# A change to a kernel

A Trainium2 kernel in Tile. Each change is traced through the code before it is run; then its result is given, and at the end why.

## The inputs

From the reference program:

~~~python
D_MODEL = 1024
BATCH = 1
SEQ = 512
DEPTH = 2
PLE_DIM = 256
HEAD_DIM = 64
SB_WIDTH = D_MODEL // 4
SB_HEADS = SB_WIDTH // HEAD_DIM
MLA_WIDTH = D_MODEL // 2
MLA_HEADS = MLA_WIDTH // HEAD_DIM
MLA_NOPE_DIM = 64
MLA_ROPE_DIM = 32
MLA_V_DIM = HEAD_DIM
MLA_Q_RANK = 384
MLA_KV_RANK = 256
CONV_WIDTH = D_MODEL // 4
CONV_K = 3
MIX_WIDTH = SB_WIDTH + MLA_WIDTH + CONV_WIDTH
IN_SIZES = (SB_WIDTH, SB_WIDTH, SB_WIDTH,
            MLA_Q_RANK, MLA_KV_RANK, MLA_ROPE_DIM,
            CONV_WIDTH, CONV_WIDTH, CONV_WIDTH)
IN_WIDTH = sum(IN_SIZES)
D_FF = 2816
Q_BLOCK = 128
ROPE_BASE = 10000.0
EPS = 1e-6
NEG_INF = -1e30
kernel_name = "hybrid_sb_mla_shortconv_macaron"
_drawn_inputs = setup_inputs
def setup_inputs(seed: int = 0) -> dict:
    key = jax.random.key(seed)
    ks = iter(jax.random.split(key, 32))
    def dense(shape, fan_in):
        return jax.random.normal(next(ks), shape, jnp.float32) * fan_in ** -0.5
    def gain(dim):
        return 1.0 + 0.05 * jax.random.normal(next(ks), (DEPTH, dim), jnp.float32)
    x = jax.random.normal(next(ks), (BATCH, SEQ, D_MODEL), jnp.float32)
    p = jax.random.normal(next(ks), (DEPTH, BATCH, SEQ, PLE_DIM), jnp.float32)
    offsets = jax.random.randint(next(ks), (BATCH, 1), 0, 1024, dtype=jnp.int32)
    positions = offsets + jnp.arange(SEQ, dtype=jnp.int32)[None, :]
    return {
        "x": x, "p": p, "positions": positions,
        "g_ffn1_pre": gain(D_MODEL),
        "w1_gate": dense((DEPTH, D_MODEL, D_FF), D_MODEL),
        "w1_up": dense((DEPTH, D_MODEL, D_FF), D_MODEL),
        "w1_down": dense((DEPTH, D_FF, D_MODEL), D_FF),
        "g_ffn1_post": gain(D_MODEL),
        "g_mix_pre": gain(D_MODEL),
        "w_in": dense((DEPTH, D_MODEL, IN_WIDTH), D_MODEL),
        "g_mla_q": gain(MLA_Q_RANK),
        "w_mla_uq": dense((DEPTH, MLA_Q_RANK, MLA_HEADS * (MLA_NOPE_DIM + MLA_ROPE_DIM)), MLA_Q_RANK),
        "g_mla_kv": gain(MLA_KV_RANK),
        "w_mla_ukv": dense((DEPTH, MLA_KV_RANK, MLA_HEADS * (MLA_NOPE_DIM + MLA_V_DIM)), MLA_KV_RANK),
        "w_conv": dense((DEPTH, CONV_K, CONV_WIDTH), CONV_K),
        "w_out": dense((DEPTH, MIX_WIDTH, D_MODEL), MIX_WIDTH),
        "g_mix_post": gain(D_MODEL),
        "g_ffn2_pre": gain(D_MODEL),
        "w2_gate": dense((DEPTH, D_MODEL, D_FF), D_MODEL),
        "w2_up": dense((DEPTH, D_MODEL, D_FF), D_MODEL),
        "w2_down": dense((DEPTH, D_FF, D_MODEL), D_FF),
        "g_ffn2_post": gain(D_MODEL),
        "g_ple_pre": gain(D_MODEL),
        "w_ple_gate": dense((DEPTH, D_MODEL, D_MODEL), D_MODEL),
        "w_ple_proj": dense((DEPTH, PLE_DIM, D_MODEL), PLE_DIM),
        "g_ple_post": gain(D_MODEL),
    }
def setup_inputs(seed=0):
    import zlib
    import numpy as np
    out = dict(_drawn_inputs(seed))
    spreads = {}
    factors = {'g_mla_q': 7.994, 'g_mla_kv': 5.278, 'g_ffn2_post': 2.95, 'g_ple_pre': 3.971}
    for name, (base, spread) in spreads.items():
        noise = np.random.default_rng([zlib.crc32(name.encode()), seed]).standard_normal(out[name].shape)
        drawn = base * np.exp(spread * noise) if base else spread * noise
        out[name] = __import__('jax').numpy.asarray(drawn.astype(out[name].dtype))
    for name, factor in factors.items():
        out[name] = (out[name] * factor).astype(out[name].dtype)
    return out
~~~

## The kernel

This version passes the check below. Parts that the changes do not touch are left out, as marked.

~~~python
import math
from contextlib import ExitStack, contextmanager, nullcontext
from types import SimpleNamespace
import numpy as np
import concourse.bass as bass
import concourse.tile as tile
from concourse import mybir
from concourse._compat import with_exitstack
F32 = mybir.dt.float32
F32R = mybir.dt.float32r
I32 = mybir.dt.int32
AF = mybir.ActivationFunctionType
ALU = mybir.AluOpType
PSUM = bass.MemoryType.PSUM
P = 128
S = 512
D = 1024
DEPTH = 2
NK = D // P
DFF = 2816
NF = DFF // P
TB = S // P
EPS = 1e-6
NEG = -(2.0**100)
HEADS = 8
WBUFS = {"raw": 4, "wh": 8, "wl": 8}
AT_DOWN = (3, 13)
AT_OUT = (9, 18)
AT_PLE = (8, 14)
AT_END = (8, 16)
FIRST = 3
ROW_AT = 5
MORE = 1
PROJ = 8
LAST_POOL = (2, 6)
DIRECT = 2
ON_FFN1 = 'vv gg vg'
ON_FFN2 = 'vv vv vv'
ON_MIX = 'vg vg vg'
ON_PLE = 'vv vg vg'
ON_IN = 'vv'
ON_VT = 'v'
ON_VAL = 'vv'
ON_PAIR = 'gv'
ON_WO1 = 'g'
ON_WO2 = 'v'
E_SPH = 'v'
E_SPL = 'v'
E_WH = 'a'
E_WL = 'g'
E_MH = 'v'
E_PTH = 'a'
E_CU = 'v'
E_CY = 'v'
E_CL = 'g'
E_ROT = 'g'
E_QH = 'a'
E_QL = 'g'
E_KH = 'a'
E_KL = 'g'
E_PART = 'a'
E_PROJ = 'a'
E_NORM = 'avvv'
FOLD = 'kq'
LAST_DOWN = 1
LAST_OUT = 8
LAST_PLE = 2
SLOTS = {"a": 20, "m": 16, "s": 35}
HID_TAGS = {"s": "m" * 8 + "a" * 10 + "s" * 4, "m": "a" * 10 + "s" * 12}
BANKS = {"z": 3, "s": 2, "v": 1, "d": 1, "f": 1}
DENSE = 'zfdszzs'
DENSE_MIX = 'fssd'
KEY_TILES = 4
MIX_ORDER = 'k0 s0 lk s1 s2 lq s3 c0 r0 p0 c1 v0 p1 m0 f4 m1 f5 r1 p2 m2 f7 f6 m3 p3 m4 m5 m6 f3 m7 f0 f2 f1'
DOWN_CHUNKS = ((0, 8), (8, 16), (16, 22))
HALVES = (slice(0, S // 2), slice(S // 2, S))
OUT_ORDER = (0, 1, 6, 7, 2, 3, 4, 5)
EARLY = (6, 4, 4, 6, 4, 4, 5, 5)
WO_ORDER = [int(s[1]) for s in MIX_ORDER.split() if s[0] == "f"], range(NK)
WO_COLS = [], []
for _cols, _order, _late in zip(WO_COLS, WO_ORDER, (0, 1)):
    _w = [8 - EARLY[m] if _late else EARLY[m] for m in _order]
    _cols += [None] * NK
    for _i, _m in enumerate(_order):
        _cols[_m] = sum(_w[:_i]), sum(_w[:_i + 1])
G_COLS = {}
# ... lines 87 to 94 left out
G_N = _n
C_ID, C_MS, C_MM, C_TRI, C_ONE, C_COL = 0, 128, 256, 384, 512, 640
C_N = 644
_TWO_PI = 2 * math.pi
def _centered(v):
    return v - _TWO_PI * round(v / _TWO_PI)
# ... lines 101 to 114 left out
def hybrid_trunk(ctx: ExitStack, tc: tile.TileContext, a: dict, out: bass.AP):
    nc = tc.nc
    V, A, T, G = nc.vector, nc.scalar, nc.tensor, nc.gpsimd
    cst = ctx.enter_context(tc.tile_pool(name="cst", bufs=1))
    wp = ctx.enter_context(tc.tile_pool(name="wp", bufs=1))
    sp = ctx.enter_context(tc.tile_pool(name="sp", bufs=1))
    tp = ctx.enter_context(tc.tile_pool(name="tp", bufs=3))
    ps = ctx.enter_context(tc.tile_pool(name="ps", bufs=1, space=PSUM))
    def slot(dt=F32, name="s", tag="s"):
        return sp.tile([P, S], dt, tag=tag, name=name, bufs=SLOTS[tag])
    def aslot(dt=F32, name="a"):
        return slot(dt, name, "a")
    turn, dense = [0], [DENSE]
    def bank(name="ps", tag=None):
        if tag is None:
            tag = dense[0][turn[0] % len(dense[0])]
            turn[0] += 1
        return ps.tile([P, S], F32, tag=tag, name=name, bufs=BANKS[tag])
    def copy(e, out, in_):
        if e == "a":
            A.copy(out=out, in_=in_)
        else:
            {"v": V, "g": G}[e].tensor_copy(out=out, in_=in_)
    def tt(e, out, in0, in1, op):
        {"v": V, "g": G}[e].tensor_tensor(out=out, in0=in0, in1=in1, op=op)
    def f(ap):
        return ap.bitcast(F32)
    def split(src, tag="s"):
        h, lo = slot(F32R, "h", tag), slot(F32R, "l", tag)
        A.copy(out=h, in_=src)
        V.tensor_tensor(out=lo, in0=src, in1=f(h), op=ALU.subtract)
        return h, lo
    A.preload_act_table_set("silu_and_others")
    gains = cst.tile([P, DEPTH, G_N], F32, name="gains")
    nc.scalar.dma_start(out=gains, in_=a["small"])
    x = [cst.tile([P, S], F32, name=f"x{k}") for k in range(NK)]
    def load_x(*ks):
        for k in ks:
            nc.sync.dma_start(out=x[k], in_=a["x"][:, k, :])
    load_x(0)
    con = cst.tile([P, 4], F32, name="con")
    ones_col = con[:, 3:4]
    ident = cst.tile([P, P], F32, name="ident")
    conr = cst.tile([P, 5 * P], F32R, name="conr")
# ... lines 159 to 163 left out
    def load_constants():
        nc.scalar.dma_start(out=con, in_=a["const"][:, C_COL:C_COL + 4])
        nc.scalar.dma_start(out=ident, in_=a["const"][:, C_ID:C_ID + P])
    def round_constants():
        tri = slot(name="tri")
        nc.scalar.dma_start(out=tri, in_=a["const"][:, C_MS:C_MS + 4 * P])
        A.copy(out=conr[:, 0:P], in_=ident)
        A.copy(out=conr[:, P:5 * P], in_=tri)
    half = cst.tile([P, DEPTH, 2, 8], F32, name="half")
    for l in range(DEPTH):
        for i, n in enumerate(("ffn1_post", "ffn2_post")):
            V.tensor_scalar(out=half[:, l, i, :], in0=gains[:, l, G_COLS[n]:G_COLS[n] + 8],
                            scalar1=0.5, scalar2=None, op0=ALU.mult)
    def gain(l, name, k):
        c = G_COLS[name] + k
        return gains[:, l, c:c + 1]
    def load_w(src, slabs, cols, on="vv"):
        per = S // cols
        return [w for k0 in range(0, slabs, per)
                for w in halves(load_raw(src[:, k0:min(k0 + per, slabs)], cols), on[k0 // per % len(on)])]
    def wtile(tag, n, cols, dt):
        t = wp.tile([P, n * cols], dt, tag=tag, name=tag, padded_shape=[P, S], bufs=WBUFS[tag])
        return t.rearrange("p (a b) -> p a b", a=n)
    def load_raw(src, cols):
        raw = wtile("raw", src.shape[1], cols, F32)
        nc.sync.dma_start(out=raw, in_=src)
        return raw
    def halves(raw, on="v"):
        _, n, cols = raw.shape
        h, lo = wtile("wh", n, cols, F32R), wtile("wl", n, cols, F32R)
        A.copy(out=h, in_=raw)
        (G if on == "g" else V).tensor_tensor(out=lo, in0=raw, in1=f(h), op=ALU.subtract)
        return [(h[:, k], lo[:, k]) for k in range(n)]
    def mm3(o, wh, wl, xh, xl, start, stop):
        T.matmul(o, wh, xh, start=start, stop=False)
        T.matmul(o, wh, xl, start=False, stop=False)
        T.matmul(o, wl, xh, start=False, stop=stop)
    def product(o, w, xs, first=True, cols=slice(0, S), tick=lambda: None, last=True):
        oc = o[:, cols]
        n = len(xs)
        for k in range(n):
            (wh, wl), (xh, xl) = w[k], xs[k]
            kw = dict(skip_group_check=True)
            T.matmul(oc, wh, xh[:, cols], start=first and k == 0, stop=False, **kw)
            T.matmul(oc, wh, xl[:, cols], start=False, stop=False, **kw)
            product.last = T.matmul(oc, wl, xh[:, cols], start=False, stop=last and k == n - 1, **kw)
            tick()
    def start():
        def load(t, c):
            m, j = divmod(t, 2)
            raw[t, c] = load_raw(a["w1_gu"][0, m, j][:, 4 * c:4 * c + 4], P)
        def part(k):
            g = gain(0, "ffn1_pre", k)
            h, lo = xs[k]
            A.activation(out=h, in_=x[k], func=AF.Copy, scale=g)
            V.scalar_tensor_tensor(out=lo, in0=x[k], scalar=g, in1=f(h), op0=ALU.mult, op1=ALU.subtract)
        xs = [(slot(F32R, "xh"), slot(F32R, "xl")) for _ in range(NK)]
        raw, w = {}, {}
        for k, tc_ in enumerate(((0, 0), (1, 0), (0, 1), (1, 1))):
            load(*tc_)
            load_x(k + 1)
        load_x(*range(5, NK))
        load_constants()
        for k, t in enumerate(((0, 0), (1, 0), (0, 1), (1, 1))):
            part(k)
            w[t] = halves(raw[t])
        for k, c in ((4, 0), (6, 1)):
            load(2, c)
            part(k)
            w[2, c] = halves(raw[2, c])
            part(k + 1)
        first = [(w[t, 0] + w[t, 1], bank()) for t in range(3)]
        for k in range(NK):
            for w_, o in first:
                product(o, w_[k:k + 1], xs[k:k + 1], k == 0, last=k == NK - 1)
        sq = Squares()
        for k in range(NK):
            sq.add(x[k])
        sq.fold()
        rt, rb = rstd(sq.parts(), D)
        return SimpleNamespace(xs=xs, rt=rt, rb=rb, first=first)
    def rsqrt_cols(o, v4, inv_d, between):
        c0, c1 = 0.703952253, 2.38924456
        a = 0.375 * c0**5
        lam = a**-2
        n = o.shape[1]
        t = lambda name, dt=F32: tp.tile([P, TB], dt, tag=name, name=name)[:, 0:n]
        v, y0, q, z, w = t("r_v"), t("r_y0", I32), t("r_q"), t("r_z"), t("r_w")
        y = f(y0)
        mul, add, sub = ALU.mult, ALU.add, ALU.subtract
        for op, kw in (
            (V.tensor_scalar, dict(out=v, in0=v4, scalar1=inv_d * lam, scalar2=EPS * lam, op0=mul, op1=add)),
            (V.tensor_scalar, dict(out=y0, in0=v.bitcast(I32), scalar1=-0.5, scalar2=float(0x5F1FFFF9 - 2**31),
                                   op0=mul, op1=add)),
            (V.tensor_tensor, dict(out=q, in0=v, in1=y, op=mul)),
            (V.tensor_tensor, dict(out=q, in0=q, in1=y, op=mul)),
            (V.scalar_tensor_tensor, dict(out=z, in0=q, scalar=c1, in1=y, op0=sub, op1=mul)),
            (V.tensor_tensor, dict(out=q, in0=v, in1=z, op=mul)),
            (V.tensor_tensor, dict(out=q, in0=q, in1=z, op=mul)),
            (V.scalar_tensor_tensor, dict(out=w, in0=q, scalar=-1.25 / (0.375 * c0**2), in1=q, op0=add, op1=mul)),
            (V.scalar_tensor_tensor, dict(out=o, in0=w, scalar=1.875 / (0.375 * c0**4), in1=z, op0=add, op1=mul)),
        ):
            op(**kw)
            between()
    class Rstd:
        def __init__(self, dim, cols=slice(0, S), tag="v"):
            self.dim, self.blocks, self.st, self.tag = dim, blocks(cols), None, tag
        def add(self, *sqs, last=False, cols=None):
            for n, sq in enumerate(sqs):
                for b in blocks(cols) if cols else self.blocks:
                    i = self.blocks.index(b)
                    start = self.st is None
                    if start:
                        self.st = bank("st", self.tag)[:, 0:len(self.blocks)]
                    T.matmul(self.st[:, i:i + 1], sq[:, b], ones_col, start=start,
                             stop=last and n == len(sqs) - 1, skip_group_check=True)
        def col(self, between=lambda: None):
            n = len(self.blocks)
            self.rt = tp.tile([P, n], F32, tag=f"rt{n}", name="rt", bufs=4)
            rsqrt_cols(self.rt, self.st, 1.0 / self.dim, between)
            return self.rt
        def row(self, out, tag):
            n = len(self.blocks)
            rb = bank("rb", tag)[:, 0:n * P]
            for b in range(n):
                T.transpose(rb[:, b * P:(b + 1) * P], self.rt[:, b:b + 1].to_broadcast([P, P]), ident)
            A.copy(out=out, in_=rb)
    def rstd(sqs, dim, tag="v"):
        r = Rstd(dim, tag=tag)
        r.add(*sqs, last=True)
        rb = slot(name="rb")
        rt = r.col()
        r.row(rb, tag)
        return rt, rb
    def blocks(cols):
        return [slice(c, c + P) for c in range(cols.start, cols.stop, P)]
    class Squares:
        def __init__(self, cols=slice(0, S), tag="s", tiles=None):
            self.cols, self.tag, self.tiles = cols, tag, tiles
            self.acc, self.last, self.n = None, None, 0
        def tile(self):
            if self.tiles is None:
                return slot(name="sq", tag=self.tag)
            return self.tiles[0 if self.n == 0 else 1 + self.n % (len(self.tiles) - 1)]
        def add(self, src):
            c, t = self.cols, self.tile()
            self.fold()
            A.activation(out=t[:, c], in_=src, func=AF.Square)
            if self.n == 0:
                self.acc = t
            else:
                self.last = t
            self.n += 1
        def fold(self):
            if self.last is not None:
                c = self.cols
                G.tensor_tensor(out=self.acc[:, c], in0=self.acc[:, c], in1=self.last[:, c], op=ALU.add)
                self.last = None
        def parts(self):
            return [t for t in (self.acc, self.last) if t is not None]
    class Entry:
        def __init__(self, l, name, update, row_b, tag):
            self.l, self.name, self.update, self.row_b = l, name, update, row_b
            self.xs = [(slot(F32R, "xh", tag), slot(F32R, "xl", tag)) for _ in range(NK)]
            self.tiles = [slot(name="sq") for _ in range(4)]
            self.sqs = [self.half(HALVES[0])]
        def half(self, c):
            sq = Squares(c, tiles=self.tiles)
            with tc.manual_schedule(engines={V.engine}):
# ... lines 333 to 346 left out
        def products(self, tiles, more=lambda: None):
            ca, cb = HALVES
            with tc.manual_schedule(engines={T.engine}):
                for k in range(NK):
                    for w, o in tiles:
                        product(o, w[k:k + 1], self.xs[k:k + 1], k == 0, ca, last=k == NK - 1)
                    if k == ROW_AT:
                        self.row_b()
            self.sqs.append(self.half(cb))
            for w, o in tiles:
                product(o, w, self.xs, False, cb)
            more()
            r = Rstd(D)
            with tc.issue_after(product.last.ins):
                for sq, c in zip(self.sqs, HALVES):
                    r.add(*sq.parts(), cols=c, last=True)
            self.rb = slot(name="rb")
            self.rt = r.col()
            r.row(self.rb, "v")
        @contextmanager
        def later(self):
            with ExitStack() as e:
                for i in self.tail:
                    e.enter_context(tc.issue_after(i))
                yield
    def finish(ys, sq, last, compute, evac, gcol, nxt, at, xtag="s"):
        rb = slot(name="rbs")
        direct = {m: slot(name="sq") for m in list(last)[-DIRECT:]}
        tiles = [slot(name="sq") for _ in range(3 if len(last) > DIRECT else 0)]
        def evacuate(m, c, o, sqh, parts):
            if m in direct:
                t = direct[m]
                evac(m, c, o)
                A.activation(out=t[:, c], in_=ys[m][:, c], func=AF.Square)
                parts.append(t)
            else:
                evac(m, c, o)
                sqh.add(ys[m][:, c])
        ca, cb = HALVES
        ra, rb_ = Rstd(D, ca), Rstd(D, cb)
        sqa, sqb = (Squares(c, tiles=tiles) for c in HALVES)
        pa, pb, steps = [], [], [0]
        sq.fold()
        for m in last:
            evacuate(m, ca, compute(m, ca), sqa, pa)
            if len(pa) == 1:
                sqa.fold()
        def tick():
            steps[0] += 1
            if steps[0] == at[0]:
                ra.add(*sq.parts(), *sqa.parts(), *pa, last=True)
                ra.col()
            elif steps[0] == at[1]:
                ra.row(rb[:, ca], None)
                rb_.add(*sq.parts())
        with tc.manual_schedule(engines={T.engine}):
            for m in last:
                o = compute(m, cb, tick)
                rb_.add(*pb[-1:])
                evacuate(m, cb, o, sqb, pb)
                if len(pb) == 1:
                    sqb.fold()
            assert steps[0] >= at[1]
            rb_.add(*sqb.parts())
        rb_.add(*pb[-1:], last=True)
        def row_b():
            rb_.row(rb[:, cb], None)
        def update(k, c):
            scale(k, c)
            add(k, c)
        def scale(k, c):
            y = ys[k][:, c]
            e = G if k % 2 or nxt is None and k in LAST_POOL else V
            e.tensor_tensor(out=y, in0=y, in1=rb[:, c], op=ALU.mult)
        def add(k, c):
            V.scalar_tensor_tensor(out=x[k][:, c], in0=ys[k][:, c], scalar=gcol(k), in1=x[k][:, c],
                                   op0=ALU.mult, op1=ALU.add)
            if nxt is None:
                nc.sync.dma_start(out=out[:, k, c], in_=x[k][:, c])
        if nxt is None:
            with tc.manual_schedule(engines={V.engine}):
                order = [k for k in range(NK) if k % 2 == 0 and k not in LAST_POOL]
# ... lines 429 to 431 left out
                todo = list(order)
                def between():
                    if todo:
                        add(todo.pop(0), ca)
                between()
                between()
                rb_.col(between)
                while todo:
                    between()
                row_b()
                for k in order:
                    update(k, cb)
            return None
        rb_.col()
        return Entry(*nxt, update, row_b, xtag)
    def ffn(l, idx, state, nxt, xtag="s", early=None):
        xs = state.xs
        hid, banks = [], {}
        order = [(m, j) for m in range(NF) for j in range(2)]
        def weights(m, j, on="vv"):
            return load_w(a[f"w{idx + 1}_gu"][l, m, j], NK, P, on)
        def activate(m):
            g1, u1 = slot(name="g1"), slot(name="u1")
            V.tensor_tensor(out=g1, in0=banks[m, 0], in1=rb, op=ALU.mult)
            A.activation(out=g1, in_=g1, func=AF.Silu)
            V.tensor_tensor(out=u1, in0=banks[m, 1], in1=rb, op=ALU.mult)
            V.tensor_tensor(out=u1, in0=g1, in1=u1, op=ALU.mult)
            hid.append(split(u1, HID_TAGS[xtag][m]))
        def one(m, j):
            w, b = weights(m, j), bank()
            product(b, w, xs)
            banks[m, j] = b
        def more():
            for t in order[FIRST:FIRST + MORE]:
                with state.later():
                    w = weights(*t)
                banks[t] = bank()
                product(banks[t], w, xs)
        done = len(order[:FIRST])
        if l == 0 and idx == 0:
            first = state.first
            round_constants()
        else:
            first = [(weights(*t, on), bank()) for t, on in zip(order[:FIRST], (ON_FFN1, ON_FFN2)[idx].split())]
            state.products(first, more)
            done += MORE
        rb = state.rb
        for t, (_, b) in zip(order, first):
            banks[t] = b
        for i, (m, j) in enumerate(order):
            if (m, j) == (2, 0) and early is not None:
                early()
            if i >= done:
                one(m, j)
            if j:
                activate(m)
        sq, ys = Squares(), {}
        def down(m):
            return [w for k0, k1 in DOWN_CHUNKS
                    for w in load_w(a[f"w{idx + 1}_down"][l, m, :, k0:k1, :], k1 - k0, P)]
        for m in range(NK - LAST_DOWN):
            o = bank()
            product(o, down(m), hid)
            ys[m] = slot(name="y")
            sq.add(o)
            V.tensor_copy(out=ys[m], in_=o)
        last = range(NK - LAST_DOWN, NK)
        w = {m: down(m) for m in last}
        def compute(m, c, tick=lambda: None):
            o = bank()
            product(o, w[m], hid, cols=c, tick=tick)
            return o
        for m in last:
            ys[m] = slot(name="y")
        def evac(m, c, o):
            V.tensor_copy(out=ys[m][:, c], in_=o[:, c])
        return finish(ys, sq, last, compute, evac, lambda k: half[:, l, idx, k:k + 1], nxt, AT_DOWN)
    def trig():
        posi = slot(I32, "posi")
        nc.scalar.dma_start(out=posi, in_=a["positions"].to_broadcast([P, S]))
        inv = con[:, 0:1]
        sign = con[:, 1:2]
        hpi = con[:, 2:3]
        M35, M23 = 1.5 * 2.0**35, 1.5 * 2.0**23
        c1 = round(_TWO_PI * 1024) / 1024
        c2 = _TWO_PI - c1
        t1, t0 = _centered(2.0**22), _centered(2.0**12)
        t1a, t0a = round(t1 * 1024) / 1024, round(t0 * 1024) / 1024
        def ts(o, i, s1, op0, s2=None, op1=ALU.bypass):
            V.tensor_scalar(out=o, in0=i, scalar1=s1, scalar2=s2, op0=op0, op1=op1)
        def fma(o, i, s, j):
            V.scalar_tensor_tensor(out=o, in0=i, scalar=s, in1=j, op0=ALU.mult, op1=ALU.add)
        ang, a1, a0, m1, m0, sm, n, r = (slot(name=q) for q in ("ang", "a1", "a0", "m1", "m0", "sm", "nn", "r"))
        V.tensor_copy(out=ang, in_=posi)
        ts(ang, ang, inv, ALU.mult)
        ts(a1, ang, M35, ALU.add, M35, ALU.subtract)
        V.tensor_tensor(out=a0, in0=ang, in1=a1, op=ALU.subtract)
        ts(m1, a1, 2.0**-22, ALU.mult, M23, ALU.add)
        ts(m1, m1, M23, ALU.subtract)
        ts(a1, a1, 2.0**-12, ALU.mult)
        fma(m0, m1, -1024.0, a1)
        ts(sm, m1, t1a, ALU.mult)
        fma(sm, m0, t0a, sm)
        V.tensor_tensor(out=n, in0=sm, in1=a0, op=ALU.add)
        ts(n, n, 1 / _TWO_PI, ALU.mult, M23, ALU.add)
        ts(n, n, M23, ALU.subtract)
        fma(r, n, -c1, sm)
        V.tensor_tensor(out=r, in0=r, in1=a0, op=ALU.add)
        fma(r, n, -c2, r)
        fma(r, m1, t1 - t1a, r)
        fma(r, m0, t0 - t0a, r)
        ts(n, r, 1 / _TWO_PI, ALU.mult, M23, ALU.add)
        ts(n, n, M23, ALU.subtract)
        fma(r, n, -c1, r)
        fma(r, n, -c2, r)
        lim = float(np.nextafter(np.float32(math.pi), np.float32(0)))
        ts(r, r, lim, ALU.min, -lim, ALU.max)
        A.activation(out=sin, in_=r, func=AF.Sin, scale=sign)
        V.scalar_tensor_tensor(out=r, in0=r, scalar=-1.0, in1=r, op0=ALU.mult, op1=ALU.max)
        A.activation(out=cos, in_=r, func=AF.Sin, scale=-1.0, bias=hpi)
    swap = [(i + 16) % 32 for i in range(32)]
    def sb_head(h, q, k, v, mix):
        pr, r0 = h // 2, 64 * (h % 2)
        rows = slice(r0, r0 + 64)
        qh, ql = q[pr]
# ... lines 557 to 561 left out
        sph, spl, wh, wl, z = [], [], [], [], []
# ... lines 563 to 586 left out
        def after(n):
            for j, _ in groups[n]:
                for j2 in range(j, TB):
                    b, c0 = where[j2]
                    w = S - j2 * P
                    lhs = ntri_r if j2 == j else nones_r
                    o = zj[j][:, (j2 - j) * P:]
                    for t in (sph, spl):
                        T.matmul(o, lhs, t[b][:, c0:c0 + w], start=False, stop=True, skip_group_check=True)
        def weights(n):
            w = widths[n]
            e, hh, ll = aslot(name="w"), aslot(F32R, "wh"), aslot(F32R, "wl")
            A.activation(out=e[:, :w], in_=z[n][:, :w], func=AF.Exp)
            copy(E_WH, hh[:, :w], e[:, :w])
            tt(E_WL, ll[:, :w], e[:, :w], f(hh[:, :w]), ALU.subtract)
            wh.append(hh)
            wl.append(ll)
# ... lines 604 to 615 left out
        pv(wh, wl, where, vh, vl, pr, rows, mix)
    def pv(wh, wl, where, vh, vl, pr, rows, mix):
        o = bank("pv", "v")
        for j in range(TB):
            bnk, c0 = where[j]
            w = S - j * P
            vc = slice(pr * P, (pr + 1) * P)
            mm3(o[:, j * P:], vh[j][:, vc], vl[j][:, vc], wh[bnk][:, c0:c0 + w], wl[bnk][:, c0:c0 + w],
                j == 0, j == TB - 1)
        mh, ml = mix
        copy(E_MH, mh[rows], o[rows])
        V.tensor_tensor(out=ml[rows], in0=o[rows], in1=f(mh[rows]), op=ALU.subtract)
    MSCALE = 96.0**-0.5
    def mla_head(q, k, vh, vl, pr, rows, mix):
        qh, ql = q
# ... lines 631 to 633 left out
        mx = tp.tile([P, TB], F32, tag="mx", name="mx")
        sm = tp.tile([P, TB], F32, tag="sm", name="sm")
# ... lines 636 to 666 left out
        where, wh, wl = {}, [], []
# ... lines 668 to 681 left out
    def mixer(l, state, nxt):
        xs = state.xs
        dense[0] = DENSE_MIX
        def in_tile(m, tag=None):
            w = load_w(a["win_f"][l, m], NK, P, ON_IN)
            o = bank("in", tag)
            product(o, w, xs)
            return o
        def scaled(o, r, name="c"):
            c = slot(name=name)
            V.tensor_tensor(out=c, in0=o, in1=r, op=ALU.mult)
            return c
# ... lines 694 to 707 left out
        first = [(load_w(a["win_f"][l, m], NK, P, on), bank("in", t))
                 for m, t, on in zip((5, 6, 7, 8)[:FIRST], "zzzf", ON_MIX.split())]
        rest = []
        def more():
            for m, t in ((5, "z"), (6, "z"), (7, "z"), (8, "f"))[FIRST:]:
                with state.later():
                    w = load_w(a["win_f"][l, m], NK, P)
                rest.append(bank("in", t))
                product(rest[-1], w, xs)
        state.products(first, more)
        rt, rb = state.rt, state.rb
# ... lines 719 to 727 left out
        for k0, k1 in ((0, 3), (3, 6), (6, 8)):
# ... lines 729 to 740 left out
        krt = tp.tile([P, TB, 32], F32, tag="krt", name="krt", bufs=1)
# ... lines 742 to 748 left out
        halves = {}
        def mix(k):
            if k not in halves:
                halves[k] = slot(F32R, "mh", "m"), slot(F32R, "ml", "m")
            return halves[k]
# ... lines 754 to 783 left out
        def latents(n):
            if n == "k":
                hs, (norms["kt"], norms["k"]) = latent((0, 1), "mla_kv")
                ckv.extend(hs)
            else:
                hs, (_, norms["q"]) = latent((2, 3, 4), "mla_q")
                cq.extend(hs)
# ... lines 791 to 806 left out
        def rotary(g):
            uqw = load_w(a["uq_r"][l, :, g], 3, P)
            o = bank("qr", "d")
            for k in range(3):
                mm3(o, *uqw[k], *cq[k], k == 0, k == 2)
            qr, qs = scaled(o, norms["q"], "qr"), slot(name="qs")
            V.stream_shuffle(out=qs, in_=qr, mask=swap)
            V.tensor_tensor(out=qr, in0=qr, in1=cos, op=ALU.mult)
            V.tensor_tensor(out=qs, in0=qs, in1=sin, op=ALU.mult)
            rope[g] = qr, qs
        heads = {}
        def project(pr):
            g, p2 = int(pr) // 2, int(pr) % 2
            rq_b, rkv_b = norms["q"], norms["k"]
            qr, qs = rope[g]
            w = load_w(a["pair"][l, pr], 5, P, ON_PAIR)
            qo = bank("qo", "d")
            for k in range(3):
                mm3(qo, *w[k], *cq[k], k == 0, k == 2)
            qs_ = []
            for j in range(2):
                rows = slice(64 * j, 64 * j + 64)
                r32 = slice(32 * (2 * p2 + j), 32 * (2 * p2 + j) + 32)
                qf, qh, ql = slot(name="qf"), slot(F32R, "qh"), slot(F32R, "ql")
                V.tensor_tensor(out=qf[0:64], in0=qo[rows], in1=rq_b[rows], op=ALU.mult)
                tt(E_ROT, qf[64:96], qr[r32], qs[r32], ALU.add)
                copy(E_QH, qh[0:96], qf[0:96])
                tt(E_QL, ql[0:96], qf[0:96], f(qh[0:96]), ALU.subtract)
                qs_.append((qh, ql))
            ko = bank("ko", "d")
            for k in range(2):
                mm3(ko, *w[3 + k], *ckv[k], k == 0, k == 1)
            for j in range(2):
                rows = slice(64 * j, 64 * j + 64)
                kf = slot(name="kf")
                V.tensor_tensor(out=kf[0:64], in0=ko[rows], in1=rkv_b[rows], op=ALU.mult)
                kh, kl = keys[(2 * pr + j) % KEY_TILES]
                copy(E_KH, kh[0:64], kf[0:64])
                tt(E_KL, kl[0:64], kf[0:64], f(kh[0:64]), ALU.subtract)
                heads[2 * pr + j] = qs_[j], (kh, kl)
        def mla(h):
            pr, j = h // 2, h % 2
            mla_head(*heads[h], *zip(*vm), pr, slice(64 * j, 64 * j + 64), mix(2 + pr))
        def sb(h):
            sb_head(h, q, kk, (vh, vl), mix(h // 2))
        part, wo = {}, {}
        def wo_slabs(m, late):
            c0, c1 = WO_COLS[late][m]
            for c in range(c0 // 4, -(-c1 // 4)):
                if (late, c) not in wo:
                    n = min(4, max(WO_COLS[late])[1] - 4 * c)
                    wo[late, c] = load_w(a[f"wo_{'ab'[late]}"][l, :, 4 * c:4 * c + n], n, P, (ON_WO1, ON_WO2)[late])
            return [wo[late, c // 4][c % 4] for c in range(c0, c1)]
        def out_first(m):
            ks = [mix(k) for k in OUT_ORDER[:EARLY[m]]]
            o = bank("wo", "f")
            product(o, wo_slabs(m, 0), ks)
            part[m] = slot(name="part")
            copy(E_PART, part[m], o)
        table = tc.keep_in_program_order(A.preload_act_table_set("natural_log_exp_and_others"))
        with tc.issue_after(table.ins):
            for step in MIX_ORDER.split():
                fn = dict(s=sb, m=mla, f=out_first, p=project, r=rotary, c=conv, l=latents, v=values, k=rotary_key)[step[0]]
                fn(int(step[1]) if step[1].isdigit() else step[1])
        sq = Squares()
        dense[0] = DENSE
# ... lines 873 to 878 left out
        last = range(NK - LAST_OUT, NK)
        w = {m: wo_slabs(m, 1) for m in last}
        ys = part
        def compute(m, c, tick=lambda: None):
            o = bank("wo")
            product(o, w[m], ks[m], cols=c, tick=tick)
            return o
        def evac(m, c, o):
            V.tensor_tensor(out=ys[m][:, c], in0=o[:, c], in1=ys[m][:, c], op=ALU.add)
        return finish(ys, sq, last, compute, evac, lambda k: gain(l, "mix_post", k), nxt, AT_OUT)
    def ple(l, state, nxt):
        xs = state.xs
        pin, proj = [], []
# ... lines 892 to 895 left out
        def project(m):
            if m % 4 == 0:
                project.w = load_w(a["ple_proj"][l, m // 4], 8, P)
            o = bank()
            product(o, project.w[m % 4 * 2:m % 4 * 2 + 2], pin)
            t = aslot(name="pp")
            copy(E_PROJ, t, o)
            proj.append(t)
        def weights(m, on="vv"):
            return load_w(a["ple_gate"][l, m], NK, P, on)
        def evac(m, c, o):
            g1, y = slot(name="g1"), ys[m][:, c]
            V.tensor_tensor(out=g1[:, c], in0=o[:, c], in1=rb[:, c], op=ALU.mult)
            A.activation(out=g1[:, c], in_=g1[:, c], func=AF.Sigmoid)
            evac.last = V.tensor_tensor(out=y, in0=proj[m][:, c], in1=g1[:, c], op=ALU.mult)
        sq, ys = Squares(), proj
        first = [(weights(m, ON_PLE.split()[m]), bank()) for m in range(FIRST)]
        state.products(first, lambda: [project(m) for m in range(PROJ)])
        rb = state.rb
# ... lines 915 to 924 left out
        last = range(NK - LAST_PLE, NK)
        w = {m: weights(m) for m in last}
        def compute(m, c, tick=lambda: None):
            o = bank()
            product(o, w[m], xs, cols=c, tick=tick)
            return o
        return finish(ys, sq, last, compute, evac, lambda k: gain(l, "ple_post", k), nxt, AT_PLE if nxt else AT_END, "m")
    cos = cst.tile([P, S], F32, name="cos")
    sin = cst.tile([P, S], F32, name="sin")
    state = start()
    for l in range(DEPTH):
        state = ffn(l, 0, state, (l, "mix_pre"), xtag="m" if l else "s", early=None if l else trig)
        state = mixer(l, state, (l, "ffn2_pre"))
        state = ffn(l, 1, state, (l, "ple_pre"))
        state = ple(l, state, (l + 1, "ffn1_pre") if l + 1 < DEPTH else None)
def _tiles(w):
    l, kk, mm = w.shape
    return w.reshape(l, kk // P, P, mm // P, P).transpose(0, 3, 2, 1, 4)
def _layout(i):
    L = DEPTH
# ... lines 945 to 963 left out
    wo = _tiles(i["w_out"])[:, :, :, list(OUT_ORDER)]
    for n, late in (("wo_a", 0), ("wo_b", 1)):
# ... lines 966 to 969 left out
    cols = [i["g_" + n].reshape(L, -1, P).transpose(2, 0, 1) for n in list(G_COLS)[:-1]]
# ... lines 971 to 974 left out
def kernel(**inputs):
# ... lines 976 to 979 left out
    aps = {
        k: nc.dram_tensor(f"in_{k}", v.shape, mybir.dt.from_np(v.dtype), kind="ExternalInput").ap()
        for k, v in arrays.items()
    }
    out = nc.dram_tensor("out", (P, NK, S), F32, kind="ExternalOutput").ap()
# ... lines 985 to 990 left out
~~~

## The check

Each version is built for the chip and then run in the instruction-level simulator with its race detector on. The run must end, and the outputs must be finite and agree with the reference within bounds. A version can fail by a data race, a semaphore race, a deadlock, NaN or inf, wrong values, a read of memory that it has not written, or a refusal by the build. The simulator fills memory that was never written with NaN and refuses most reads of bytes that still belong to an earlier tile. Tile gives a tile its slot at its first write; tiles of one tag take their slots in the order in which the code first writes them, while other ready work may be reordered; a deadlock over slots is found when the kernel is built.

## Change 1, to the kernel above

~~~diff
--- before.py
+++ after.py
@@ -23,7 +23,7 @@
 EPS = 1e-6
 NEG = -(2.0**100)
 HEADS = 8
-WBUFS = {"raw": 4, "wh": 8, "wl": 8}
+WBUFS = {"raw": 7, "wh": 6, "wl": 6, "tw": 3}
 AT_DOWN = (3, 13)
 AT_OUT = (9, 18)
 AT_PLE = (8, 14)
@@ -65,8 +65,13 @@
 LAST_DOWN = 1
 LAST_OUT = 8
 LAST_PLE = 2
-SLOTS = {"a": 20, "m": 16, "s": 35}
-HID_TAGS = {"s": "m" * 8 + "a" * 10 + "s" * 4, "m": "a" * 10 + "s" * 12}
+SLOTS = {"a": 20, "m": 16, "s": 33}
+EARLY_HID = 10
+LATE_TAGS = "m" * 8 + "s" * 4
+PLAIN = 2
+ON_FORM = {"b11": "g", "b21": "g", "b22": "g", "t1": "v", "t2": "v", "t3": "g", "t4": "v"}
+ON_T3 = "g"
+PLAIN_BANKS = "sszf"
 BANKS = {"z": 3, "s": 2, "v": 1, "d": 1, "f": 1}
 DENSE = 'zfdszzs'
 DENSE_MIX = 'fssd'
@@ -177,10 +182,10 @@
     def gain(l, name, k):
         c = G_COLS[name] + k
         return gains[:, l, c:c + 1]
-    def load_w(src, slabs, cols, on="vv"):
+    def load_w(src, slabs, cols, on="vv", tag=None):
         per = S // cols
         return [w for k0 in range(0, slabs, per)
-                for w in halves(load_raw(src[:, k0:min(k0 + per, slabs)], cols), on[k0 // per % len(on)])]
+                for w in halves(load_raw(src[:, k0:min(k0 + per, slabs)], cols), on[k0 // per % len(on)], tag)]
     def wtile(tag, n, cols, dt):
         t = wp.tile([P, n * cols], dt, tag=tag, name=tag, padded_shape=[P, S], bufs=WBUFS[tag])
         return t.rearrange("p (a b) -> p a b", a=n)
@@ -188,9 +193,12 @@
         raw = wtile("raw", src.shape[1], cols, F32)
         nc.sync.dma_start(out=raw, in_=src)
         return raw
-    def halves(raw, on="v"):
+    def halves(raw, on="v", tag=None):
         _, n, cols = raw.shape
-        h, lo = wtile("wh", n, cols, F32R), wtile("wl", n, cols, F32R)
+        if tag is None:
+            h, lo = wtile("wh", n, cols, F32R), wtile("wl", n, cols, F32R)
+        else:
+            h, lo = (slot(F32R, t, tag)[:, 0:n * cols].rearrange("p (a b) -> p a b", a=n) for t in ("wh", "wl"))
         A.copy(out=h, in_=raw)
         (G if on == "g" else V).tensor_tensor(out=lo, in0=raw, in1=f(h), op=ALU.subtract)
         return [(h[:, k], lo[:, k]) for k in range(n)]
@@ -232,7 +240,7 @@
             part(k)
             w[2, c] = halves(raw[2, c])
             part(k + 1)
-        first = [(w[t, 0] + w[t, 1], bank()) for t in range(3)]
+        first = [(w[t, 0] + w[t, 1], bank("ps", PLAIN_BANKS[t])) for t in range(3)]
         for k in range(NK):
             for w_, o in first:
                 product(o, w_[k:k + 1], xs[k:k + 1], k == 0, last=k == NK - 1)
@@ -240,9 +248,10 @@
         for k in range(NK):
             sq.add(x[k])
         sq.fold()
-        rt, rb = rstd(sq.parts(), D)
-        return SimpleNamespace(xs=xs, rt=rt, rb=rb, first=first)
-    def rsqrt_cols(o, v4, inv_d, between):
+        eps = eps_col()
+        rt, rb = rstd(sq.parts(), D, keep=eps)
+        return SimpleNamespace(xs=xs, rt=rt, rb=rb, first=first, eps=eps)
+    def rsqrt_cols(o, v4, inv_d, between, eps=None, keep=None):
         c0, c1 = 0.703952253, 2.38924456
         a = 0.375 * c0**5
         lam = a**-2
@@ -251,8 +260,12 @@
         v, y0, q, z, w = t("r_v"), t("r_y0", I32), t("r_q"), t("r_z"), t("r_w")
         y = f(y0)
         mul, add, sub = ALU.mult, ALU.add, ALU.subtract
+        if eps is None:
+            first = V.tensor_scalar, dict(out=v, in0=v4, scalar1=inv_d * lam, scalar2=EPS * lam, op0=mul, op1=add)
+        else:
+            first = V.scalar_tensor_tensor, dict(out=v, in0=v4, scalar=inv_d * lam, in1=eps, op0=mul, op1=add)
         for op, kw in (
-            (V.tensor_scalar, dict(out=v, in0=v4, scalar1=inv_d * lam, scalar2=EPS * lam, op0=mul, op1=add)),
+            first,
             (V.tensor_scalar, dict(out=y0, in0=v.bitcast(I32), scalar1=-0.5, scalar2=float(0x5F1FFFF9 - 2**31),
                                    op0=mul, op1=add)),
             (V.tensor_tensor, dict(out=q, in0=v, in1=y, op=mul)),
@@ -265,9 +278,12 @@
         ):
             op(**kw)
             between()
+        if keep is not None:
+            V.tensor_scalar(out=keep, in0=v, scalar1=EPS, scalar2=None, op0=mul)
     class Rstd:
-        def __init__(self, dim, cols=slice(0, S), tag="v"):
+        def __init__(self, dim, cols=slice(0, S), tag="v", eps=None, keep=None):
             self.dim, self.blocks, self.st, self.tag = dim, blocks(cols), None, tag
+            self.kw = dict(eps=eps if eps is None else eps[:, cols.start // P:cols.stop // P], keep=keep)
         def add(self, *sqs, last=False, cols=None):
             for n, sq in enumerate(sqs):
                 for b in blocks(cols) if cols else self.blocks:
@@ -280,7 +296,7 @@
         def col(self, between=lambda: None):
             n = len(self.blocks)
             self.rt = tp.tile([P, n], F32, tag=f"rt{n}", name="rt", bufs=4)
-            rsqrt_cols(self.rt, self.st, 1.0 / self.dim, between)
+            rsqrt_cols(self.rt, self.st, 1.0 / self.dim, between, **self.kw)
             return self.rt
         def row(self, out, tag):
             n = len(self.blocks)
@@ -288,8 +304,10 @@
             for b in range(n):
                 T.transpose(rb[:, b * P:(b + 1) * P], self.rt[:, b:b + 1].to_broadcast([P, P]), ident)
             A.copy(out=out, in_=rb)
-    def rstd(sqs, dim, tag="v"):
-        r = Rstd(dim, tag=tag)
+    def eps_col():
+        return tp.tile([P, TB], F32, tag="eps", name="eps", bufs=2)
+    def rstd(sqs, dim, tag="v", keep=None):
+        r = Rstd(dim, tag=tag, keep=keep)
         r.add(*sqs, last=True)
         rb = slot(name="rb")
         rt = r.col()
@@ -356,7 +374,8 @@
             for w, o in tiles:
                 product(o, w, self.xs, False, cb)
             more()
-            r = Rstd(D)
+            self.eps = eps_col()
+            r = Rstd(D, keep=self.eps)
             with tc.issue_after(product.last.ins):
                 for sq, c in zip(self.sqs, HALVES):
                     r.add(*sq.parts(), cols=c, last=True)
@@ -369,7 +388,7 @@
                 for i in self.tail:
                     e.enter_context(tc.issue_after(i))
                 yield
-    def finish(ys, sq, last, compute, evac, gcol, nxt, at, xtag="s"):
+    def finish(ys, sq, last, compute, evac, gcol, nxt, at, xtag="s", eps=None):
         rb = slot(name="rbs")
         direct = {m: slot(name="sq") for m in list(last)[-DIRECT:]}
         tiles = [slot(name="sq") for _ in range(3 if len(last) > DIRECT else 0)]
@@ -383,7 +402,7 @@
                 evac(m, c, o)
                 sqh.add(ys[m][:, c])
         ca, cb = HALVES
-        ra, rb_ = Rstd(D, ca), Rstd(D, cb)
+        ra, rb_ = Rstd(D, ca, eps=eps), Rstd(D, cb, eps=eps)
         sqa, sqb = (Squares(c, tiles=tiles) for c in HALVES)
         pa, pb, steps = [], [], [0]
         sq.fold()
@@ -444,47 +463,159 @@
             return None
         rb_.col()
         return Entry(*nxt, update, row_b, xtag)
+    def input_forms(l, name, xs, xtag):
+        tag = "m" if xtag == "s" else "s"
+        made = {n: [] for n in ("s1", "s2", "s3", "s4")}
+        c1, c2 = HALVES
+        def scaled_x(k, c):
+            t = aslot(name="xg").rearrange("p (a b) -> p a b", a=2)
+            for i in range(2):
+                A.activation(out=t[:, i], in_=x[k + i][:, c], func=AF.Copy, scale=gain(l, name, k + i))
+            return t.rearrange("p a b -> p (a b)")
+        def keep(n, t, on):
+            h, lo = slot(F32R, "fh", tag), slot(F32R, "fl", tag)
+            A.copy(out=h, in_=t)
+            tt(on, lo, t, f(h), ALU.subtract)
+            made[n].append((h, lo))
+        for k in (0, 2):
+            a11, a12 = scaled_x(k, c1), scaled_x(k + 4, c1)
+            a21, a22 = scaled_x(k, c2), scaled_x(k + 4, c2)
+            s1, s2 = a22, aslot(name="s2")
+            tt("g", s1, a21, a22, ALU.add)
+            tt("v", s2, a11, s1, ALU.subtract)
+            keep("s2", s2, "v")
+            tt("g", a21, a11, a21, ALU.subtract)
+            keep("s3", a21, "v")
+            keep("s1", s1, "g")
+            tt("v", a12, a12, s2, ALU.add)
+            keep("s4", a12, "v")
+        def pieces(n):
+            if n[0] == "s":
+                return [(h[:, i * 256:i * 256 + 256], lo[:, i * 256:i * 256 + 256])
+                        for h, lo in made[n] for i in range(2)]
+            c = HALVES[int(n[1]) - 1]
+            k0 = 4 * (int(n[2]) - 1)
+            return [(h[:, c], lo[:, c]) for h, lo in xs[k0:k0 + 4]]
+        return {n: pieces(n) for n in ("a11", "a12", "a22", "s1", "s2", "s3", "s4")}
+    class Unit:
+        def __init__(self, src, forms, z):
+            self.forms = forms
+            self.raw = {n: load_raw(src[j][:, k0:k0 + 4], P)
+                        for n, j, k0 in (("b11", 0, 0), ("b21", 0, 4), ("b12", 1, 0), ("b22", 1, 4))}
+            self.z = z
+            self.bank = {}
+        def form(self, n):
+            r = self.raw
+            if n == "t2":
+                r["t1"] = wtile("tw", 4, P, F32)
+                tt("v", r["t1"], r["b12"], r["b11"], ALU.subtract)
+                r["t2"] = wtile("tw", 4, P, F32)
+                tt("v", r["t2"], r["t1"], r["b22"], ALU.subtract)
+            elif n == "t3":
+                r["t3"] = r["b12"]
+                tt(ON_T3, r["t3"], r["b22"], r["b12"], ALU.subtract)
+            elif n == "t4":
+                r["t4"] = r["b21"]
+                tt("v", r["t4"], r["b21"], r["t2"], ALU.add)
+            return halves(r[n], ON_FORM[n])
+        def product(self, to, wn, xn, first):
+            w = self.form(wn)
+            if to not in self.bank:
+                self.bank[to] = bank("u" + to, {"x": "z", "y": "s", "z": self.z}[to])
+            o = self.bank[to][:, 0:256]
+            kw = dict(skip_group_check=True)
+            for k, ((wh, wl), (xh, xl)) in enumerate(zip(w, self.forms[xn])):
+                T.matmul(o, wh, xh, start=first and k == 0, stop=False, **kw)
+                T.matmul(o, wh, xl, start=False, stop=False, **kw)
+                T.matmul(o, wl, xh, start=False, stop=k == 3, **kw)
+            return o
+        def p1(self):
+            self.g, self.u = slot(name="g1"), slot(name="u1")
+            A.copy(out=self.g[:, 0:256], in_=self.product("x", "b11", "a11", True))
+        def p2(self):
+            o = self.product("z", "b21", "a12", True)
+            V.tensor_tensor(out=self.g[:, 0:256], in0=o, in1=self.g[:, 0:256], op=ALU.add)
+        def p6(self):
+            A.copy(out=self.g[:, 256:512], in_=self.product("x", "t2", "s2", False))
+        def p7(self):
+            self.o7 = self.product("y", "t3", "s3", True)
+        def p5(self):
+            u = self.u[:, 256:512]
+            A.copy(out=u, in_=self.product("x", "t1", "s1", False))
+            V.tensor_tensor(out=u, in0=self.o7, in1=u, op=ALU.add)
+        def p3(self):
+            A.copy(out=self.u[:, 0:256], in_=self.product("x", "b22", "s4", False))
+        def p4(self, rb):
+            o, g = self.product("y", "t4", "a22", False), self.g
+            V.tensor_tensor(out=g[:, 256:512], in0=o, in1=g[:, 256:512], op=ALU.add)
+            V.tensor_tensor(out=g, in0=g, in1=rb, op=ALU.mult)
+            A.activation(out=g, in_=g, func=AF.Silu)
+            V.tensor_tensor(out=g, in0=g, in1=self.u, op=ALU.mult)
+            return g
     def ffn(l, idx, state, nxt, xtag="s", early=None):
         xs = state.xs
-        hid, banks = [], {}
-        order = [(m, j) for m in range(NF) for j in range(2)]
+        hid, late, banks = [], [], {}
+        order = [(m, j) for m in range(PLAIN) for j in range(2)]
+        src = a[f"w{idx + 1}_gu"]
         def weights(m, j, on="vv"):
-            return load_w(a[f"w{idx + 1}_gu"][l, m, j], NK, P, on)
+            return load_w(src[l, m, j], NK, P, on)
+        def hidden(h):
+            if len(hid) < EARLY_HID:
+                hid.append(split(h, "a"))
+            else:
+                late.append(h)
         def activate(m):
-            g1, u1 = slot(name="g1"), slot(name="u1")
+            g1 = slot(name="g1")
             V.tensor_tensor(out=g1, in0=banks[m, 0], in1=rb, op=ALU.mult)
             A.activation(out=g1, in_=g1, func=AF.Silu)
-            V.tensor_tensor(out=u1, in0=banks[m, 1], in1=rb, op=ALU.mult)
-            V.tensor_tensor(out=u1, in0=g1, in1=u1, op=ALU.mult)
-            hid.append(split(u1, HID_TAGS[xtag][m]))
+            V.tensor_tensor(out=g1, in0=banks[m, 1], in1=g1, op=ALU.mult)
+            hidden(g1)
         def one(m, j):
-            w, b = weights(m, j), bank()
+            w, b = weights(m, j), bank("ps", PLAIN_BANKS[2 * m + j])
             product(b, w, xs)
             banks[m, j] = b
         def more():
-            for t in order[FIRST:FIRST + MORE]:
+            for i in range(FIRST, FIRST + MORE):
                 with state.later():
-                    w = weights(*t)
-                banks[t] = bank()
-                product(banks[t], w, xs)
-        done = len(order[:FIRST])
+                    w = weights(*order[i])
+                banks[order[i]] = bank("ps", PLAIN_BANKS[i])
+                product(banks[order[i]], w, xs)
         if l == 0 and idx == 0:
-            first = state.first
+            first, done = state.first, FIRST
             round_constants()
         else:
-            first = [(weights(*t, on), bank()) for t, on in zip(order[:FIRST], (ON_FFN1, ON_FFN2)[idx].split())]
+            first = [(weights(*t, on), bank("ps", b))
+                     for t, on, b in zip(order[:FIRST], (ON_FFN1, ON_FFN2)[idx].split(), PLAIN_BANKS)]
             state.products(first, more)
-            done += MORE
+            done = FIRST + MORE
         rb = state.rb
         for t, (_, b) in zip(order, first):
             banks[t] = b
-        for i, (m, j) in enumerate(order):
-            if (m, j) == (2, 0) and early is not None:
-                early()
-            if i >= done:
-                one(m, j)
-            if j:
-                activate(m)
+        for t in order[done:]:
+            one(*t)
+        forms = input_forms(l, f"ffn{idx + 1}_pre", xs, xtag)
+        for m in range(PLAIN):
+            activate(m)
+        if early is not None:
+            early()
+        prev = None
+        for m in range(PLAIN, NF + 1):
+            u = Unit(src[l, m], forms, "df"[m % 2]) if m < NF else None
+            if u:
+                u.p1()
+                u.p2()
+            if prev:
+                prev.p3()
+            if u:
+                u.p6()
+            if prev:
+                hidden(prev.p4(rb))
+            if u:
+                u.p7()
+                u.p5()
+            prev = u
+        hid += [split(h, t) for h, t in zip(late, LATE_TAGS)]
+        turn[0] += 2 * NF
         sq, ys = Squares(), {}
         def down(m):
             return [w for k0, k1 in DOWN_CHUNKS
@@ -505,7 +636,7 @@
             ys[m] = slot(name="y")
         def evac(m, c, o):
             V.tensor_copy(out=ys[m][:, c], in_=o[:, c])
-        return finish(ys, sq, last, compute, evac, lambda k: half[:, l, idx, k:k + 1], nxt, AT_DOWN)
+        return finish(ys, sq, last, compute, evac, lambda k: half[:, l, idx, k:k + 1], nxt, AT_DOWN, eps=state.eps)
     def trig():
         posi = slot(I32, "posi")
         nc.scalar.dma_start(out=posi, in_=a["positions"].to_broadcast([P, S]))
@@ -855,7 +986,7 @@
             for c in range(c0 // 4, -(-c1 // 4)):
                 if (late, c) not in wo:
                     n = min(4, max(WO_COLS[late])[1] - 4 * c)
-                    wo[late, c] = load_w(a[f"wo_{'ab'[late]}"][l, :, 4 * c:4 * c + n], n, P, (ON_WO1, ON_WO2)[late])
+                    wo[late, c] = load_w(a[f"wo_{'ab'[late]}"][l, :, 4 * c:4 * c + n], n, P, (ON_WO1, ON_WO2)[late], (None, "a")[late])
             return [wo[late, c // 4][c % 4] for c in range(c0, c1)]
         def out_first(m):
             ks = [mix(k) for k in OUT_ORDER[:EARLY[m]]]
~~~

### Trace

1. Hunks in order.
 - `WBUFS`: raw 4→7, wh and wl 8→6, new `tw` 3.
 - `SLOTS["s"]` 35→33. `HID_TAGS` is replaced by `EARLY_HID`, `LATE_TAGS`, `PLAIN`, `ON_FORM`, `ON_T3`, `PLAIN_BANKS`.
 - `load_w`/`halves` gain `tag`.
 - `start` names its banks s, s, z and makes an eps column.
 - `rsqrt_cols` and `Rstd` gain `eps` and `keep`; `rstd` gains `keep`. `Entry.products` keeps eps, and `finish` reads it.
 - `input_forms` uses tags a and m/s. `Unit` uses raw, tw, wh, wl and banks z, s, d/f.
 - `ffn` is rewritten around 2 plain and 20 product units, with `turn[0] += 2 * NF`.
 - The late `wo` slabs go to tag a.

2. Is the seven-product algebra right? The code forms s1=a21+a22, s2=a11−s1, s3=a11−a21, s4=a12+s2, and t1=b12−b11, t2=t1−b22, t3=b22−b12, t4=b21+t2. Bank x holds P1, then P1+P6, then +P5, then +P3. s2 and t2 are both negated against the usual form, so P6 keeps its sign. t4 is negated, so bank y holds P7−P4. Gate first half is P1+P2; gate second half is P1+P6+P7−P4; up second half is P1+P6+P5+P7; up first half is P1+P6+P5+P3. All four agree with the block product.

3. Are in-place forms read too late? `s1` is a22's bytes, and a22 is not needed afterwards, because form "a22" comes from `xs`. `r["t3"] = r["b12"]` is written in p7, after p6 built t1 from b12. `r["t4"] = r["b21"]` is written in p4, after p2 used b21. Code order gives Tile these dependencies.

4. Accumulation. p1 has `start=first and k == 0`, which clears the bank's bits and sets them on columns 0–255. Later products pass `first=False` on the same columns, so they add. In y, p7 starts and p4 adds. Reads between them (A.copy, `self.o7`) are tracked accesses. `skip_group_check=True` covers the reopened groups.

5. The dropped rb factor. `u` is not multiplied by rb, so y is short by a per-token factor r. Normalising y needs eps/r² = EPS(mean+EPS). `keep` is v·EPS with v=lam(mean+EPS), and the finish computes v4·inv_d·lam + keep. The scale is consistent. The eps tile is [P,4]; the halves take columns 0–1 and 2–3. The new `scalar_tensor_tensor` has one PSUM input and one SBUF input, which VectorE allows.

6. Slots, middle unit.
 - raw: the previous unit still holds b21 and b22, the new one holds four: 6 of 7.
 - tw: previous t2 plus new t1, t2: 3 of 3; previous t1 ended at its p5.
 - z banks: u.x and prev.x, 2 of 3. y is taken at p7 after prev.p4. d and f alternate.
 - Tag m (or s for the other xtag): 4 forms × 2 × 2 = 16.
 - Tag a: 5 per trip, 10 in all, then 20 for ten split tiles.

7. Tag s at unit 21 just after prev.p4: xs or forms 16, rb 1, late 11, g and u of unit 21, u of unit 20: 31 of 33. Then eight late splits go to m and four to s, after forms and xs are finished. The handover to the next Entry has ys 8, xs 16, sq 4, rbs 1, which is 29, once the down products free hid.

8. wh of 6. `start` holds 2×3=6. `Entry.products` holds 6, and the weights in `more` need the second-half products of the first tile, which do not depend on `more`. The late wo list is 26 slabs, seven loads, 14 tiles in a, so it no longer needs seven wh. Mixer weights live at once in the left-out lines cannot be counted, nor can the peak of s in the mixer.

9. Bytes per partition. wp: 22×2048=45056; sp: 69×2048=141312; x 16384; cos/sin 4096; conr 2560; ident 512. These sum to 209920 of about 212992. Large pools changed by +2 and −2 slots, so net zero; eps adds 2 padded columns, about 64 bytes. The small tiles are partly left out, so the remainder cannot be closed exactly, but growth is tiny.

10. Could `row_b` wait for ever? In `Entry.products` the T order is fixed, and `row_b` takes `bank("rb", None)` after the two s banks were opened by the plain tiles. Those s banks are released only by `activate`, which needs rb, which needs the second half, which needs `row_b`. If the dense turn names 's', the build finds a cycle. Which tag is named?

11. Before the change three dense turns preceded this one; now none do, so the turn at that row moves by three. `turn[0] += 2 * NF` restores the count only afterwards. With M the turn at the end of the first mixer, the three rows fall at M+17, M+92 (taking three dense banks in the left-out ple lines) and the second mixer's M2+17. 's' stands at indices 3 and 6 of 'zfdszzs'. M depends on bank calls in left-out mixer lines (such as latent and conv). Under that count M≡1 mod 7 is the only residue missing 's' at all three. The printed lines do not fix M, so this remains an open risk, not an established cycle.

12. Remaining places. `late` has 12 entries and `LATE_TAGS` 12. `Unit` gets `None` only at m=22, where only prev runs p3 and p4. Every half of g and u is written before p4 reads it whole. The n=2 wo tile takes `[:, 0:256]` and is read only in its two slabs.

13. Weighing: algebra, eps, in-place reuse and every slot count that can be formed hold. The riskiest new access is the t3/t4 overwriting of raw tiles, closed by p6 and p2 standing earlier. The bank turn of step 11 is the main route to failure, as a build-time deadlock, with the mixer's unseen s and wh peaks next. The forecast is a pass, with a real allowance for deadlock.

Verdict before the run: it passes the check (chance of passing: 62 in 100).

### Result

The version deadlocked.

~~~text
DeadlockException: Deadlock detected!
Tile raw_13052 (needed by I-13053, InstDMACopy from kernel.py::194) is waiting for a slot of tag 'raw' (without tag= or offset=, a tile's tag is its name) of pool 'wp' (bufs=7); all of that tag's slots are held by raw_12799, raw_12805, raw_12947, raw_12949, raw_12951, raw_12953, raw_13050.
Tile wh_12801 (needed by I-12803, InstTensorCopy from kernel.py::202) is waiting for a slot of tag 'wh' (without tag= or offset=, a tile's tag is its name) of pool 'wp' (bufs=6); all of that tag's slots are held by wh_12561, wh_12567, wh_12574, wh_12580, wh_12587, wh_12593.
Tile rb_12654 (needed by I-12655, InstMatmult from kernel.py::305) is waiting for a slot of tag 's' of pool 'ps' (bufs=2); all of that tag's slots are held by ps_12571, ps_12584.
If the tiles on a line above must be live at the same time, raise bufs= for their tag or give some of them another tag.
  line 1116, in kernel: with tile.TileContext(nc, schedule_with_timeline_sim=True) as tc:
~~~

## Trying a fix

Steps 10 and 11 of the trace found this route. rb_12654 is `row_b`'s bank: its dense turn names 's', whose two slots ps_12571 and ps_12584 hold; wh_12801 and raw_13052 wait behind it. The "ss" heading `PLAIN_BANKS` must leave one slot free for each dense tag.

~~~diff
--- before.py
+++ after.py
@@ -72,5 +72,5 @@
 ON_FORM = {"b11": "g", "b21": "g", "b22": "g", "t1": "v", "t2": "v", "t3": "g", "t4": "v"}
 ON_T3 = "g"
-PLAIN_BANKS = "sszf"
+PLAIN_BANKS = "szzf"
 BANKS = {"z": 3, "s": 2, "v": 1, "d": 1, "f": 1}
 DENSE = 'zfdszzs'
~~~

Before `row_b` the three plain tiles now hold one of two 's' banks and two of three 'z' banks. 'd' and 'f' are open, since the 'f' tile comes in `more`, after `row_b`. So every letter of `DENSE` leaves a slot, whatever the turn. Unit 2 can take the third 'z' bank, and `activate` frees the others. The total of banks and the dense turns stay as they were. The risk left is a later deadlock or a fault in values that this one hid. Chance of passing: 78 in 100.

The patched version passed the check.

The run confirms that moving one plain tile from 's' to 'z' removes the deadlock, and that no second fault hid behind it in the check; the patched version was not run on a chip. The patch cures the fault: the row finds a slot on any dense turn. The plain tiles now hold two of the three 'z' banks, so fewer are open to the first units until `activate` frees them. No other place had to be mended for the check to pass.

## Why change 1 failed

A tile waits while all slots of its tag are held, as the message shows, so a drawn tag must not be one filled by tiles that wait on that draw. Before the change the three tiles of an `ffn` entry and the row took four consecutive turns of `DENSE = 'zfdszzs'`. No three in a row name both 's' entries, and no four ask for more of any tag than `BANKS` gives.

On a chip. The build stops while the instructions are being ordered, so no program exists and nothing reaches a chip.

The trace in hindsight. Step 10 found the exact circle and asked the right question; step 11 left it open, and step 13, which still named the bank turn as the main route to failure, forecast a pass. Step 11's own arithmetic, recounted, holds under its assumptions: rows at M+17 and M+92, the second mixer's at M2+17, and only one residue of M modulo 7 misses 's' at all three. Six of seven residues therefore deadlock, yet the step ended "this remains an open risk, not an established cycle".

The forecast gave the deadlock less weight than step 11's own count of residues supports. In the printed code nothing ties the row's turn to the fixed banks, since `bank("ps", b)` no longer advances `turn`, and the row is drawn at three entries to `ffn`.

Step 13's "every slot count that can be formed hold" passes over step 10, which had counted the two 's' banks as held when the row is drawn. Step 8 left the mixer's peak of tag s and its live `wh` tiles open; the patched version passed with both counts as the change set them, so neither was a fault in the check.

To carry over. When a change gives some PSUM tiles fixed tags while another tile still draws its tag from a rotating turn, check that the drawn tag can never be one whose slots are all held by tiles waiting on that draw. If most residues of an unseen turn count hit the full tag, forecast the deadlock.
